# A change to a kernel

A Trainium2 kernel in raw Bass. Each change is traced through the code before it is run; then its result is given, and at the end why.

## The inputs

From the reference program:

~~~python
D_MODEL = 1024
BATCH = 1
SEQ = 256
DEPTH = 2
N_MIXERS = 4
NORM_EPS = 1e-6
Q_BLOCK = 128
ROPE_THETA = 10000.0
FFN_HIDDEN = -(-(8 * D_MODEL // 3) // 256) * 256
HEAD_DIM = 64
NSA_HEADS = D_MODEL // HEAD_DIM
NSA_GROUPS = 4
NSA_CMP_STRIDE = 16
NSA_CMP_LEN = 2 * NSA_CMP_STRIDE
NSA_CMP_HIDDEN = 4 * HEAD_DIM
NSA_SEL_LEN = 64
NSA_N_SEL = 16
NSA_N_LOCAL = 2
NSA_WINDOW = 512
NSA_IN = NSA_HEADS * HEAD_DIM + 6 * NSA_GROUPS * HEAD_DIM + 3 * NSA_HEADS
MLA_HEADS = D_MODEL // 64
MLA_Q_LORA = 3 * D_MODEL // 8
MLA_KV_LORA = D_MODEL // 4
MLA_NOPE = 64
MLA_ROPE = 32
MLA_V = 64
MLA_IN = MLA_Q_LORA + MLA_KV_LORA + MLA_ROPE
RET_HEADS = D_MODEL // 256
RET_QK = 256
RET_V = 2 * RET_QK
RET_CHUNK = 128
RET_IN = 2 * RET_HEADS * RET_QK + 2 * RET_HEADS * RET_V
SSD_INNER = 2 * D_MODEL
SSD_HEADDIM = 64
SSD_HEADS = SSD_INNER // SSD_HEADDIM
SSD_GROUPS = 4
SSD_STATE = 128
SSD_CONV = 4
SSD_CHUNK = 128
SSD_CONV_CH = SSD_INNER + 2 * SSD_GROUPS * SSD_STATE
~~~

The reference program's inputs, by name, type and shape:

~~~text
x: float32 [1, 256, 1024]
c: float32 [1, 1024]
positions: int32 [1, 256]
ada_w: float32 [2, 1024, 6144]
ada_b: float32 [2, 6144]
norm_mix: float32 [2, 1024]
norm_ffn: float32 [2, 1024]
ffn_w_in: float32 [2, 1024, 5632]
ffn_w_out: float32 [2, 2816, 1024]
nsa_w_in: float32 [1, 1024, 2608]
nsa_q_norm: float32 [1, 64]
nsa_k_norm: float32 [1, 3, 64]
nsa_cmp_pe: float32 [1, 2, 32, 64]
nsa_cmp_w1: float32 [1, 2, 2048, 256]
nsa_cmp_w2: float32 [1, 2, 256, 64]
nsa_w_out: float32 [1, 1024, 1024]
mla_w_in: float32 [1, 1024, 672]
mla_q_a_norm: float32 [1, 384]
mla_kv_a_norm: float32 [1, 256]
mla_w_q_b: float32 [1, 384, 1536]
mla_w_kv_b: float32 [1, 256, 2048]
mla_q_norm: float32 [1, 96]
mla_k_norm: float32 [1, 96]
mla_w_out: float32 [1, 1024, 1024]
ret_w_in: float32 [0, 1024, 6144]
ret_gn_w: float32 [0, 2048]
ret_w_out: float32 [0, 2048, 1024]
ssd_w_in: float32 [0, 1024, 5152]
ssd_conv_w: float32 [0, 4, 3072]
ssd_conv_b: float32 [0, 3072]
ssd_dt_bias: float32 [0, 32]
ssd_a_log: float32 [0, 32]
ssd_d: float32 [0, 32]
ssd_norm: float32 [0, 2048]
ssd_w_out: float32 [0, 2048, 1024]
~~~

## The kernel

This version passes the check below. Parts that the changes do not touch are left out, as marked.

~~~python
from contextlib import ExitStack
import numpy as np
import concourse.bass as bass
from concourse import mybir
F32 = mybir.dt.float32
F32R = mybir.dt.float32r
BF16 = mybir.dt.bfloat16
I32 = mybir.dt.int32
ACT = mybir.ActivationFunctionType
ALU = mybir.AluOpType
X = mybir.AxisListType.X
P = 128
S = 256
T = S // P
# ... lines 15 to 20 left out
H = 16
DH = 64
G = 4
R = H // G
STRIDE = 16
CLEN = 32
NCMP = S // STRIDE - 1
# ... lines 28 to 30 left out
QKV = H * DH + 6 * G * DH
NG = 3 * H
QL, KVL, ROT, NOPE = 384, 256, 32, 64
DQ = NOPE + ROT
QU = R * DQ
# ... lines 36 to 66 left out
U_KVC, U_KVS, U_KVW, U_QA, U_GATE, U_CMPK, U_QB, U_CMPV = range(8)
# ... lines 68 to 92 left out
T_P0 = _batches(2 * H, "act", "dve")
# ... lines 94 to 102 left out
T_P1 = _batches(H, "act", "dve")
# ... lines 104 to 110 left out
def trunk(nc, x_in, c_in, positions, ada_w, ada_b, norm_mix, norm_ffn, ffn_w_in, ffn_w_out,
# ... lines 112 to 115 left out
    with ctx:
        def sb(name, shape, dt, stack=ctx):
            return stack.enter_context(nc.sbuf_tensor(name, shape, dt))
        def sem(name):
            return ctx.enter_context(nc.semaphore(name))
# ... lines 121 to 126 left out
        st_hi = sb("st_hi", [P, KD, S], F32R)
        st_lo = sb("st_lo", [P, KD, S], F32R)
        compression = ExitStack()
        with compression:
            a_hi = sb("a_hi", [P, CM, G * CP], F32R, compression)
# ... lines 132 to 134 left out
        ident = sb("ident", [P, P], F32)
        ident_b = sb("ident_b", [P, P], BF16)
        ones = sb("ones", [P, P], F32)
        tri = sb("tri", [P, P], BF16)
        cmp_mask = sb("cmp_mask", [P, T, H // 2 * CP], BF16)
        cond = sb("cond", [P, KD], F32)
        gain_cols = sb("gain_cols", [P, 4, KD], F32)
        ada_cols = sb("ada_cols", [P, NSEG, KD], F32)
        scale_cols = sb("scale_cols", [P, 4, KD], F32)
        nsa_gains = sb("nsa_gains", [P, 4], F32)
        pe_cols = sb("pe_cols", [P, 2, CM], F32)
        w2 = sb("w2", [P, 2, CH // P, DH], F32)
        lat_gains = sb("lat_gains", [P, 5], F32)
        q_gain_row = sb("q_gain_row", [P, ROT], F32)
        k_gain_row = sb("k_gain_row", [P, ROT], F32)
        qk_gain_cols = sb("qk_gain_cols", [P, 2], F32)
        pos_i = sb("pos_i", [P, T], I32)
        inv = sb("inv", [P, ROT // 2], F32)
        cs = sb("cs", [P, 2, T, ROT // 2], F32)
        trig = sb("trig", [P, 3, T * ROT // 2], F32)
        stat = sb("stat", [P, 8, 32], F32)
        table_exp = sb("table_exp", [P, 1], F32)
        nmax = sb("nmax", [P, 4, 2], F32)
        sums = sb("sums", [P, 4, T * R], F32)
        coef = sb("coef", [P, 3, T * R], F32)
        lin = [ctx.enter_context(nc.psum_tensor(f"lin{n}", [P, 512], F32)) for n in range(4)]
        tp = [ctx.enter_context(nc.psum_tensor(f"tp{n}", [P, 512], F32)) for n in range(2)]
        sc = [ctx.enter_context(nc.psum_tensor(f"sc{n}", [P, 512], F32)) for n in range(2)]
        score = [sc[0], sc[1], lin[2], lin[3]]
        CMP_BANKS = [lin[2], lin[3], lin[0], lin[1]]
        nsa = ExitStack()
        with nsa:
# ... lines 167 to 173 stand in the diff
            gates = sb("gates", [P, T, NG], F32, nsa)
# ... lines 175 to 182 stand in the diff
        probc_t = scratch[:, 0:2 * 512].rearrange("p (b n) -> p b n", b=2)
        sc_t = z_flat[:, 3 * 512:4 * 512]
        ffn = ExitStack()
        with ffn:
            hid_hi = sb("hid_hi", [P, FK * S], F32R, ffn)
            hid_lo = sb("hid_lo", [P, FK * S], F32R, ffn)
            silu_a = sb("silu_a", [P, 2, T, HU], F32, ffn)
            hid = sb("hid", [P, 2, T, HU], F32, ffn)
        mla = ExitStack()
        with mla:
            proj1 = sb("proj1", [P, T, MLA_IN], F32, mla)
            q_tok = sb("q_tok", [P, T, H * DQ], F32, mla)
            k_tok = sb("k_tok", [P, T, H, DQ], F32, mla)
            v_tok = sb("v_tok", [P, T, H, DH], F32, mla)
            q_sq = sb("q_sq", [P, T, QU], F32, mla)
            cs_q = sb("cs_q", [P, 4, T, ROT // 2], F32, mla)
            q1_t = sb("q1_t", [P, H, S], F32, mla)
            k1_t = sb("k1_t", [P, H, S], F32, mla)
        q_flat = q_t[:].rearrange("p k s -> p (k s)")
        sq_keys = [q_flat[:, 1024:1536], q_flat[:, 1536:2048]]
        sq_queries = [q_flat[:, 0:1024], q_flat[:, 1024:2048]]
        q_squares = [tfull[:].rearrange("p b n -> p (b n)")[:, 0:T * QU].rearrange("p (t n) -> p t n", t=T),
                     q_sq[:]]
        kv_t = q_flat[:, 0:1024].rearrange("p (b n) -> p b n", b=2)
        o0 = kdup_o[:, :, :].rearrange("p t n -> p (t n)").rearrange("p (t n) -> p t n", t=T)
        q_tok_flat = q_tok[:, :, :].rearrange("p t n -> p (t n)")
        k_tok_flat = k_tok[:, :, :, :].rearrange("p t h d -> p (t h d)")
        o1 = q_tok_flat[:, 0:T * D].rearrange("p (t n) -> p t n", t=T)
        prob1 = k_tok_flat[:, 0:9 * P].rearrange("p (b n) -> p b n", b=3)
        prob1_t = k_tok_flat[:, 9 * P:15 * P].rearrange("p (b n) -> p b n", b=2)
        small_in = sem("small_in")
        x_in_done = sem("x_in_done")
# ... lines 215 to 222 left out
        tp_empty_act = sem("tp_empty_act")
        tp_empty_dve = sem("tp_empty_dve")
        tp_empty = {"act": tp_empty_act, "dve": tp_empty_dve}
# ... lines 226 to 256 left out
        scored = sem("scored")
# ... lines 258 to 262 left out
        cmp_added = sem("cmp_added")
        exped = sem("exped")
# ... lines 265 to 313 left out
        def weight_slot(b):
# ... lines 315 to 323 left out
            for first, c0 in NSA_UNITS.items():
# ... lines 325 to 352 left out
        smalls += [
            (nsa_gains[0:64, 0:1], nsa_q_norm.rearrange("l p -> p l")),
            (nsa_gains[64:128, 0:1], nsa_q_norm.rearrange("l p -> p l")),
            (nsa_gains[0:64, 1:4], nsa_k_norm[0].rearrange("b p -> p b")),
            (nsa_gains[64:128, 1:4], nsa_k_norm[0].rearrange("b p -> p b")),
# ... lines 358 to 421 left out
        def _(pool):
# ... lines 423 to 440 left out
            nc.gpsimd.memset(ident_b[:], 0.0)
            nc.gpsimd.memset(tri[:], 0.0)
            nc.gpsimd.memset(v_cmp[:], 0.0)
            link(nc.gpsimd.memset(cmp_mask[:], 0.0))
            for t in (ident, ident_b):
                nc.gpsimd.affine_select(out=t[:], in_=t[:], compare_op=ALU.not_equal, fill=1.0, base=0,
                                        pattern=[[-1, P]], channel_multiplier=1)
            nc.gpsimd.affine_select(out=tri[:], in_=tri[:], compare_op=ALU.is_ge, fill=MASKED,
                                    base=0, pattern=[[-1, P]], channel_multiplier=1)
            for t in range(T):
                last = nc.gpsimd.affine_select(
                    out=cmp_mask[:, t, :], in_=cmp_mask[:, t, :], compare_op=ALU.is_ge, fill=MASKED,
                    base=t * P - CLEN + 1, pattern=[[0, H // 2], [-STRIDE, CP]], channel_multiplier=1)
# ... lines 454 to 485 left out
        def _(act):
# ... lines 487 to 493 left out
            def high(s, i=None, landed_at=None):
# ... lines 495 to 499 left out
                nc.scalar.activation(part_of(w_hi, s), raw_part(s), ACT.Copy).then_inc(hi_ready, 1)
# ... lines 501 to 506 left out
            def squares_of_x(k, n, tiles=range(T)):
                for t in tiles:
# ... lines 509 to 515 left out
            def scaled_high(batch, k0, nk, scale, shift=None):
# ... lines 517 to 522 left out
                for k in range(nk):
                    src = tp[batch % 2][:, k * S:(k + 1) * S]
                    dst = tfull[:, parity, k * S:(k + 1) * S]
                    if shift is None:
                        ins = nc.scalar.activation(dst, src, ACT.Copy, scale=scale[:, k:k + 1])
                    else:
                        ins = nc.scalar.activation(dst, src, ACT.Identity, scale=scale[:, k:k + 1],
                                                   bias=shift[:, k:k + 1])
                link(ins)
                nc.scalar.activation(st_hi[:, k0:k0 + nk, :], tfull[:, parity, 0:nk * S].rearrange(
                    "p (k s) -> p k s", k=nk), ACT.Copy).then_inc(st_high, 1)
# ... lines 534 to 538 left out
            def high_from_tp(batch, dst):
                act.wait_ge(tp_filled, batch + 1)
                nc.scalar.activation(dst, tp[batch % 2][:], ACT.Copy).then_inc(st_high, 1)
            def output_high(batch0):
                for m, (k0, nk) in enumerate(PIECES):
                    act.wait_ge(tp_filled, batch0 + m + 1)
                    nc.scalar.activation(st_hi[:, k0:k0 + nk, :].rearrange("p k s -> p (k s)"),
                                         tp[(batch0 + m) % 2][:, 0:nk * S], ACT.Copy).then_inc(st_high, 1)
            def attention(n_items, item0, tp0, prob_b, prob_tb):
                for n in range(n_items + 2):
                    if n < n_items:
                        m = item0 + n
                        step, r = divmod(n, R)
                        act.wait_ge(maxed, m + 1)
                        if n >= 3:
                            act.wait_ge(tp_filled, tp0 + n - 2)
                        for t in range(T):
                            w = (t + 1) * P
                            c0 = t * P
                            e = nc.scalar.activation(
                                prob_b[:, n % 3, c0:c0 + w], score[n % 4][:, c0:c0 + w], ACT.Exp,
                                bias=nmax[:, n % 4, t:t + 1],
                                accum_out=sums[:, step % 4, t * R + r:t * R + r + 1])
                        e.then_inc(exped, 1)
                    if n >= 2 and TP_EMPTIED[tp0 + n - 2] == "act":
                        b = tp0 + n - 2
                        act.wait_ge(tp_filled, b + 1)
                        nc.scalar.activation(prob_tb[:, (n - 2) % 2, 0:3 * P], tp[b % 2][:, 0:3 * P],
                                             ACT.Copy).then_inc(tp_empty_act, 1)
            def feed_forward(up, down, unit0, tp0):
                def unit(u, i=None):
                    for q in range(4):
                        s = up + 4 * u + 4 + q
                        b = s // 2
                        if q == 2 and (u > 0 or i is not None):
                            batch = tp0 + u - 1
                            act.wait_ge(tp_filled, at(i, batch + 1, 2))
                            nc.scalar.activation(hid_hi[:, bass.ds(at(i, (u - 1) * 512, 1024), 512)],
                                                 tp[batch % 2][:], ACT.Copy).then_inc(st_high, 1)
# ... lines 578 to 613 left out
            def empty_unit(unit, s_end, dst, c0, n, sq=None):
                high_to(s_end + 4)
                unit_done(s_end)
                for t in range(T):
                    bank = lin[2 * (unit % 2) + t]
                    if sq is not None:
                        w = sq.shape[1] // T
                        nc.scalar.activation(sq[:, t * w:(t + 1) * w], bank[:, 0:w], ACT.Square)
                    ev = nc.scalar.activation(dst[:, t, c0:c0 + n], bank[:, 0:n], ACT.Copy)
                ev.then_inc(unit_empty_act, 1)
            def blocks_high(b):
                act.wait_ge(a_full, b + 1)
                nc.scalar.activation(a_hi[:].rearrange("p m c -> p (m c)"), scratch[:],
                                     ACT.Copy).then_inc(a_high, 1)
            def compressed_hidden(b, unit, s_end):
                high_to(s_end + 4)
                unit_done(s_end)
                nc.scalar.activation(tfull[:, 0, b * CH:(b + 1) * CH], lin[2 * (unit % 2)][:, 0:CH],
                                     ACT.Silu).then_inc(unit_empty_act, 1)
            def before_norm(s, k, column_halves=False):
                if not column_halves:
                    high_to(s + 2)
                squares_of_x(k, 0)
                squares_of_x(k, 1, [0])
                high_to(s + 2)
                squares_of_x(k, 1, [1])
                high_to(s + 4)
            empty_unit(U_KVC, KVC0 + 4, proj, 1024, 512)
            empty_unit(U_KVS, KVS0 + 4, proj, 1536, 512, sq_keys[0])
            for b in range(2):
                act.wait_ge(tp_filled, T_KVC + b + 1)
                nc.scalar.activation(kv_t[:, b, :], tp[(T_KVC + b) % 2][:], ACT.Copy).then_inc(tp_empty_act, 1)
                act.wait_ge(tp_empty_act, b + 1)
                for odd in range(2):
                    src = kv_t[64 * odd:64 * odd + 64, b, :].rearrange("p (j s) -> p j s", j=2)
                    act.dma_start(z[0:64, b, odd::2, :], src).then_inc(z_done, 16)
                    act.dma_start(z[64:128, b, odd::2, 0:S - 1], src[:, :, 1:S]).then_inc(z_done, 16)
            def keys_copied(b):
# ... lines 652 to 663 stand in the diff
                nc.scalar.activation(sc_t[:, b * 256:(b + 1) * 256], tp[batch % 2][:, 0:256],
                                     ACT.Copy).then_inc(tp_empty_act, 1)
            empty_unit(U_KVW, KVW0 + 4, proj, 2048, 512, sq_keys[1])
            keys_copied(0)
            blocks_high(0)
            act.wait_ge(z_done, 16 * 4 * 2)
            empty_unit(U_QA, QA0 + 4, proj, 0, 512, sq_queries[0])
            high_to(GATE0 + 2 + 4)
            unit_done(GATE0 + 2)
            nc.scalar.activation(gates_t[:], lin[2 * (U_GATE % 2)][0:NG, 0:S], ACT.Copy).then_inc(
                unit_empty_act, 1)
            high_to(QB0 + 2)
            keys_copied(1)
            compressed_hidden(0, U_CMPK, CMPK0 + 4)
            act.wait_ge(tp_filled, T_G + 1)
            nc.scalar.activation(gates[:].rearrange("p t n -> p (t n)"), tp[T_G % 2][:, 0:T * NG],
                                 ACT.Copy).then_inc(tp_empty_act, 1)
            blocks_high(1)
            act.wait_ge(xn_ready, T + 2)
            empty_unit(U_QB, QB0 + 4, proj, 512, 512, sq_queries[1])
            hidden_copied(0)
            compressed_hidden(1, U_CMPV, CMPV0 + 4)
            act.wait_ge(scale_in_gain, 1)
            for u in range(2):
                act.wait_ge(tp_filled, T_QB + u + 1)
                nc.scalar.activation(q_t[:, 4 + 2 * u:6 + 2 * u, :].rearrange("p k s -> p (k s)"),
                                     tp[(T_QB + u) % 2][:], ACT.Copy,
                                     scale=nsa_gains[:, 0:1]).then_inc(tp_empty_act, 1)
            hidden_copied(1)
            act.wait_ge(tp_empty_act, count_before(TP_EMPTIED, T_G + 1, "act"))
            nc.scalar.activation(gates[:], gates[:], ACT.Exp, scale=-1.0).then_inc(gate_exp, 1)
            for t in range(T):
                act.wait_ge(cmp_maxed, t + 1)
                nc.scalar.activation(tfull[:, t, :], tfull[:, t, :], ACT.Exp).then_inc(cmp_exped, 1)
            for t in range(T):
                act.wait_ge(tp_filled, T_PC + t + 1)
                nc.scalar.activation(probc_t[:, t, :], tp[(T_PC + t) % 2][:], ACT.Copy).then_inc(tp_empty_act, 1)
            attention(2 * H, 0, T_P0, prob, prob_t)
# ... lines 702 to 707 left out
            def latents(u, s_end, parts):
# ... lines 709 to 712 left out
                for t in range(T):
                    bank = lin[2 * ((U_IN1 + u) % 2) + t]
                    for first, last, col in parts:
                        junk = (2 * u + t) * 512 + first
                        nc.scalar.activation(scratch[:, junk:junk + last - first], bank[:, first:last],
                                             ACT.Square, accum_out=stat[:, 0, col + t:col + t + 1])
                    ev = nc.scalar.activation(proj1[:, t, c0:c0 + n], bank[:, 0:n], ACT.Copy)
                ev.then_inc(unit_empty_act, 1)
# ... lines 721 to 728 left out
            sq_view = scratch[:].rearrange("p (t h d) -> p t h d", t=T, h=H)
            for u in range(4):
                high_to(KVB1 + u + 1 + 4)
                unit_done(KVB1 + u + 1)
                for t in range(T):
                    kv = lin[2 * ((U_KVB1 + u) % 2) + t][:].rearrange("p (h d) -> p h d", d=2 * DH)
                    heads = slice(R * u, R * u + R)
                    nc.scalar.activation(k_tok[:, t, heads, 0:NOPE], kv[:, :, 0:NOPE], ACT.Copy)
                    nc.scalar.activation(sq_view[:, t, heads, :], kv[:, :, 0:NOPE], ACT.Square)
                    ev = nc.scalar.activation(v_tok[:, t, heads, :], kv[:, :, NOPE:], ACT.Copy)
                ev.then_inc(unit_empty_act, 1)
# ... lines 740 to 746 left out
            def heads_copied(batch, j, dst, which):
                act.wait_ge(tp_filled, batch + 1)
                nc.scalar.activation(dst[0:DQ, 2 * j:2 * j + 2, :].rearrange("p h s -> p (h s)"),
                                     tp[batch % 2][0:DQ, :], ACT.Copy,
                                     scale=qk_gain_cols[0:DQ, which:which + 1]).then_inc(tp_empty_act, 1)
            for u in range(4):
# ... lines 753 to 757 left out
                for t in range(T):
                    bank = lin[2 * ((U_QB1 + u) % 2) + t][:, 0:QU]
                    if u >= 2 and t == 0:
                        act.wait_ge(q_summed, u - 1)
                    nc.scalar.activation(q_squares[u % 2][:, t, :], bank, ACT.Square)
                    ev = nc.scalar.activation(q_tok[:, t, QU * u:QU * u + QU], bank, ACT.Copy)
                ev.then_inc(unit_empty_act, 1)
# ... lines 765 to 771 left out
            attention(H, 2 * H, T_P1, prob1, prob1_t)
# ... lines 773 to 777 left out
        def _(dve):
# ... lines 779 to 824 left out
            def scaled_low(k0, nk):
# ... lines 826 to 829 left out
                nc.vector.tensor_tensor(
                    st_lo[:, k0:k0 + nk, :], tfull[:, m % 2, 0:nk * S].rearrange("p (k s) -> p k s", k=nk),
# ... lines 832 to 838 left out
            def low_from_tp(batch, hi, lo, i=None):
                counts["st"] += 1
                dve.wait_ge(st_high, at(i, counts["st"], 2))
                nc.vector.tensor_tensor(lo, tp[batch % 2][:], hi.bitcast(F32), ALU.subtract).then_inc(st_ready, 1)
# ... lines 843 to 874 left out
            def attention(n_items, tp0, prob_tb, emit_step, finish_step=lambda k: None,
                          before=lambda n: None):
                for n in range(n_items + R + 3):
                    before(n)
                    if n < n_items:
                        m = counts["item"]
                        counts["item"] += 1
                        dve.wait_ge(scored, m + 1)
                        bank = score[n % 4]
                        nc.vector.tensor_reduce(nmax[:, n % 4, 0:1], bank[:, 0:P], X, ALU.max, negate=True)
                        nc.vector.tensor_reduce(nmax[:, n % 4, 1:2], bank[:, P:3 * P], X, ALU.max,
                                                negate=True).then_inc(maxed, 1)
                    if 2 <= n < n_items + 2 and TP_EMPTIED[tp0 + n - 2] == "dve":
                        b = tp0 + n - 2
                        dve.wait_ge(tp_filled, b + 1)
                        nc.vector.tensor_copy(prob_tb[:, (n - 2) % 2, 0:3 * P],
                                              tp[b % 2][:, 0:3 * P]).then_inc(tp_empty_dve, 1)
                    if n >= 2 * R and n % R == 0:
                        emit_step(n // R - 2)
                    if n >= 2 * R + 2 and n % R == 2:
                        finish_step(n // R - 2)
            def feed_forward(up, down, unit0, tp0, at_start=lambda: None, at_end=lambda: None):
                st0 = counts["st"]
                def unit(u, i=None):
                    for q in range(4):
                        s = up + 4 * u + 4 + q
                        if q == 2 and (u > 0 or i is not None):
                            batch = tp0 + u - 1
                            dve.wait_ge(st_high, at(i, st0 + u, 2))
                            cols = bass.ds(at(i, (u - 1) * 512, 1024), 512)
                            nc.vector.tensor_tensor(hid_lo[:, cols], tp[batch % 2][:],
                                                    hid_hi[:, cols].bitcast(F32),
                                                    ALU.subtract).then_inc(st_ready, 1)
                        low(s, i)
                    for t in range(T):
                        dve.wait_ge(silu_ready, at(i, silu0 + T * u + t + 1, 2 * T))
                        ins = nc.vector.tensor_tensor(hid[:, u % 2, t, :], silu_a[:, u % 2, t, :],
                                                      lin[2 * ((unit0 + u) % 2) + t][:, HU:2 * HU], ALU.mult)
                    ins.then_inc(unit_empty_dve, 1)
                silu0 = counts["silu"]
                for u in range(3):
                    unit(u)
                at_start()
                with dve.Fori(0, (FU - 5) // 2) as i:
                    unit(3, i)
                    unit(4, i)
                at_end()
                unit(FU - 2)
                unit(FU - 1)
                counts["silu"] = silu0 + T * FU
                made[0] = down + 4
                low_to(down + 5)
# ... lines 927 to 934 stand in the diff
            for a in range(2 * KD):
                pair, j = divmod(a, 4)
                part, seg = divmod(j, 2)
                slot, kt = 2 * pair + seg, 2 * pair + part
                dve.wait_ge(landed[slot % RING], 16 * (slot // RING + 1))
                chunk = raw[:, slot % RING, part * HALF:(part + 1) * HALF]
                acc = ada_acc[:, seg, :]
                if a < 2:
                    ins = nc.vector.tensor_scalar(acc, chunk, cond[:, kt:kt + 1], None, ALU.mult)
                else:
                    dve.wait_ge(ada_used, a - 1)
                    ins = nc.vector.scalar_tensor_tensor(acc, chunk, cond[:, kt:kt + 1], acc, ALU.mult,
                                                         ALU.add)
                ins.then_inc(ada_used, 1)
                if a == 2 * KD - 5:
                    normalise_x()
            ada_columns(0)
            ada_columns(1)
            dve.wait_ge(first_gain, 16)
            modulation(0, 1)
            modulated(0)
            dve.wait_ge(small_in, N_SMALL)
            nc.vector.tensor_scalar(nsa_gains[:, 0:1], nsa_gains[:, 0:1], float(DH ** -0.5), None,
                                    ALU.mult).then_inc(scale_in_gain, 1)
            dve.wait_ge(scale_in_gain, 1)
            def normed_keys(b, c0):
                link(nc.vector.tensor_reduce(stat[:, 0, 0:T * G], sq_keys[b].rearrange(
                    "p (n d) -> p n d", d=DH), X, ALU.add))
                reciprocal_roots(T * G, [(T * G, DH)])
                src = proj[:, :, c0:c0 + G * DH].rearrange("p t (g d) -> p t g d", g=G)
                dst = kdup_o[:, b, :].rearrange("p (t g u d) -> p t g u d", t=T, g=G, u=2)
                root = stat[:, 3, 0:T * G].rearrange("p (t g) -> p t g", t=T).unsqueeze(3).broadcast_to(
                    [P, T, G, DH])
# ... lines 968 to 970 left out
            def blocks(b):
                a_view = scratch[:].rearrange("p (m g c) -> p m g c", m=CM, g=G)
# ... lines 973 to 975 left out
                for g in range(G):
# ... lines 977 to 988 left out
            def scaled_copy(batch, dst, gain):
                dve.wait_ge(tp_filled, batch + 1)
                nc.vector.tensor_scalar(dst, tp[batch % 2][:], gain, None, ALU.mult).then_inc(tp_empty_dve, 1)
# ... lines 992 to 1019 left out
            for u in range(2):
                scaled_copy(T_QA + u, q_t[:, 2 * u:2 * u + 2, :].rearrange("p k s -> p (k s)"),
                            nsa_gains[:, 0:1])
# ... lines 1023 to 1027 left out
            nc.vector.tensor_copy(kc, tp[T_CK % 2][:, 0:DH]).then_inc(tp_empty_dve, 1)
# ... lines 1029 to 1036 left out
            for u in range(2):
                half_p = slice(64 * u, 64 * u + 64)
                ins = nc.vector.tensor_scalar(kc_t[half_p, u].rearrange("p g c -> p (g c)"),
                                              tp[T_KC % 2][half_p, 0:P], nsa_gains[half_p, 1:2], None, ALU.mult)
            ins.then_inc(tp_empty_dve, 1)
            dve.wait_ge(tp_filled, T_CV + 1)
            for g in range(G):
                ins = nc.vector.tensor_copy(v_cmp[CP * g:CP * g + CP, g, :],
                                            tp[T_CV % 2][CP * g:CP * g + CP, 0:DH])
# ... lines 1046 to 1049 left out
            for t in range(T):
# ... lines 1051 to 1055 left out
                nc.vector.tensor_tensor(tfull[:, t, :].rearrange("p (h c) -> p h c", c=CP), s4,
                                        mx.unsqueeze(2).broadcast_to([P, H, CP]),
# ... lines 1058 to 1061 left out
            gate_view = gates[:].rearrange("p t (g r u b) -> p t r u g b", g=G, u=2, b=3)
# ... lines 1063 to 1072 left out
            def compressed_output(n):
# ... lines 1074 to 1076 left out
                for t in range(T):
                    o_view = o0[:, t, :].rearrange("p (g r u d) -> p r u g d", g=G, u=2, d=DH)
                    for pair in range(2):
                        bank = CMP_BANKS[2 * t + pair]
                        dve.wait_ge(cmp_pv, 2 * t + pair + 1)
                        for u in range(2):
                            j = 2 * pair + u
                            cf = cstat[:, t, j * G:(j + 1) * G]
                            ins = nc.vector.tensor_tensor(
                                o_view[:, pair, u], bank[:, u * 256:(u + 1) * 256].rearrange(
                                    "p (g d) -> p g d", g=G),
                                cf.unsqueeze(2).broadcast_to([P, G, DH]), ALU.mult)
                        ins.then_inc(cmp_added, 1)
                dve.wait_ge(cmp_added, 4)
# ... lines 1091 to 1116 left out
            attention(2 * H, T_P0, prob_t, nsa_step, nsa_add, between_items)
            def odd_heads(u):
                batch = T_Q1 + 2 * u + 1
                dve.wait_ge(tp_filled, batch + 1)
                nc.vector.tensor_scalar(q1_t[0:DQ, R * u + 2:R * u + 4, :].rearrange("p h s -> p (h s)"),
                                        tp[batch % 2][0:DQ, :], qk_gain_cols[0:DQ, 0:1], None,
                                        ALU.mult).then_inc(tp_empty_dve, 1)
            def output_low(batch0):
                for m, (k0, nk) in enumerate(PIECES):
                    counts["st"] += 1
                    dve.wait_ge(st_high, counts["st"])
                    nc.vector.tensor_tensor(
                        st_lo[:, k0:k0 + nk, :].rearrange("p k s -> p (k s)"), tp[(batch0 + m) % 2][:, 0:nk * S],
# ... lines 1130 to 1154 left out
            for bits in (7, 8, 8):
                scale = 2.0 ** (bits - 1 - np.floor(np.log2(left)))
                piece = float(np.floor(left * scale) / scale)
# ... lines 1158 to 1218 left out
            nc.vector.tensor_copy(k_tok[:, :, :, NOPE:DQ], kr.unsqueeze(2).broadcast_to([P, T, H, ROT]))
            sq_view = scratch[:].rearrange("p (t h d) -> p t h d", t=T, h=H)
# ... lines 1221 to 1229 left out
            reciprocal_roots(T * H, [(T * H, NOPE)])
            low_to(QB1 + 6)
            k_nope = k_tok[:, :, :, 0:NOPE]
            nc.vector.tensor_tensor(k_nope, k_nope, k_roots.unsqueeze(3).broadcast_to([P, T, H, NOPE]),
# ... lines 1234 to 1267 left out
            def output_weights(n):
                if n % R == 1 and n < H:
                    low_to(OUT1 + n // R + 1)
            attention(H, T_P1, prob1_t, mla_step, before=output_weights)
# ... lines 1272 to 1285 left out
        def _(pe):
            xn = [0]
            def three(bank, a_h, a_l, w_h, w_l, first, last):
                nc.tensor.matmul(bank, a_h, w_h, start=first, stop=False)
                nc.tensor.matmul(bank, a_h, w_l, start=False, stop=False)
                return nc.tensor.matmul(bank, a_l, w_h, start=False, stop=last)
# ... lines 1292 to 1296 left out
            def emptied(batch):
                who = TP_EMPTIED[batch]
                empty = {"act": tp_empty_act, "dve": tp_empty_dve, "st": st_ready}[who]
# ... lines 1300 to 1303 left out
            def transposes(batch, pieces, rows=P):
                wait_tp(batch)
                for n, src in enumerate(pieces):
                    ins = nc.tensor.transpose(tp[batch % 2][0:rows, n * P:(n + 1) * P], src, ident[:])
                ins.then_inc(tp_filled, 1)
            def last_unit(unit, s0):
                wait_unit(unit)
                for tiles, slots in ((range(T), (0, 1)), ((0,), (2, 3)), ((1,), (2, 3))):
                    for q in slots:
                        s = s0 + q
                        pe.wait_ge(lo_ready, s + 1)
                        for j, k in enumerate(FOUR[q]):
                            for t in tiles:
# ... lines 1317 to 1320 left out
                        if tiles != (0,):
                            ins.then_inc(slot_used, 1)
                    if tiles == (0,):
# ... lines 1324 to 1348 left out
                k0, nk = PIECES[m]
                if k0 in (0, KD // 2):
                    next_tokens()
                transposes(batch0 + m, [scratch[:, t * D + k * P:t * D + (k + 1) * P]
                                        for k in range(k0, k0 + nk) for t in range(T)])
            def o_batch(o):
                def batch(batch0, m):
                    k0, nk = PIECES[m]
                    transposes(batch0 + m, [o[:, t, k * P:(k + 1) * P] for k in range(k0, k0 + nk)
                                            for t in range(T)])
                return batch
            def st_wait(batch0, batch):
                def wait(k):
                    for m, (k0, nk) in enumerate(PIECES):
                        if k == k0:
                            pe.wait_ge(st_ready, stationary_number(batch0) + m + 1)
                            if m + 2 < len(PIECES):
                                batch(batch0, m + 2)
                return wait
            def wait_acc(seg):
                pe.wait_ge(acc_pool, seg - 1)
                pe.wait_ge(ada_out, seg)
            def reduce_columns(seg):
                if seg >= 2:
                    wait_acc(seg)
                for k in range(KD):
                    ins = nc.tensor.matmul(sc[seg % 2][:, k:k + 1], ada_acc[:, seg % 2, k * P:(k + 1) * P],
                                           ones[:, 0:1], start=(seg >= 2), stop=(seg >= 2 or k == KD - 1))
                ins.then_inc(ada_red, 1)
            def reduce_row(seg):
                wait_acc(seg)
                for n in range(2):
                    ins = nc.tensor.matmul(sc[n][:], ones[:], ada_acc[:, seg % 2, 512 * n:512 * n + 512],
# ... lines 1382 to 1401 stand in the diff
                        transposes(tp0 + i, [prob_b[:, i % 3, j * P:(j + 1) * P] for j in range(3)])
                    if n >= 3:
                        i = n - 3
                        step, r = divmod(i, R)
                        pe.wait_ge(*emptied(tp0 + i))
                        if r == 0 and step >= 2:
                            pe.wait_ge(pv_empty, step0 + step - 1)
                        bank = lin[step % 2]
                        pt = prob_tb[:, i % 2, :]
                        nc.tensor.matmul(bank[:, r * DH:(r + 1) * DH], pt[:, 0:P], v_of(i, 0),
                                         start=True, stop=True)
                        lo = (R + r) * DH
                        nc.tensor.matmul(bank[:, lo:lo + DH], pt[:, P:2 * P], v_of(i, 0), start=True, stop=False)
                        ins = nc.tensor.matmul(bank[:, lo:lo + DH], pt[:, 2 * P:3 * P], v_of(i, 1),
                                               start=False, stop=True)
                        if r == R - 1:
                            ins.then_inc(pv_done, 1)
            def feed_forward(up, down, unit0, tp0, tp_h, at_start=lambda: None, at_end=lambda: None,
                             in_down=lambda: None):
                hid0 = stationary_number(tp0)
                wait_st = st_wait(tp_h, x_batch)
                def one(u, i=None):
                    wait_unit(unit0 + u, i)
                    for q in range(4):
                        s = up + 4 * u + q
                        pe.wait_ge(lo_ready, at(i, s + 1, 8))
                        for j in range(2):
                            k = 2 * q + j
                            if u == 0 and i is None:
                                wait_st(k)
                            for t, (ah, al) in enumerate(stationary(k)):
                                ins = three(lin[2 * ((unit0 + u) % 2) + t][:], ah, al,
                                            w_hi[:, s % RING, 512 * j:512 * j + 512],
# ... lines 1435 to 1438 left out
                def hidden(u, i=None):
# ... lines 1440 to 1443 left out
                    for n in range(4):
                        k, t = divmod(n, 2)
                        ins = nc.tensor.transpose(tp[batch % 2][:, n * P:(n + 1) * P],
# ... lines 1447 to 1457 left out
                def down_product(k, ns, tiles=range(T)):
                    for t in tiles:
                        c0 = k * S + t * P
# ... lines 1461 to 1529 left out
            def compressed(b, batch, hidden_batch):
                pe.wait_ge(*emptied(hidden_batch))
                wait_tp(batch)
                for k in range(2):
                    ins = nc.tensor.matmul(tp[batch % 2][:, 0:DH], sc_t[:, (2 * b + k) * P:(2 * b + k + 1) * P],
# ... lines 1535 to 1540 left out
            for k in range(KD):
# ... lines 1542 to 1546 left out
                bank = lin[2 * (U_GATE % 2)][0:NG, 0:S]
                nc.tensor.matmul(bank, wh, st_hi[:, k, :], start=(k == 0), stop=False)
                nc.tensor.matmul(bank, wl, st_hi[:, k, :], start=False, stop=False)
                ins = nc.tensor.matmul(bank, wh, st_lo[:, k, :], start=False, stop=(k == KD - 1))
# ... lines 1551 to 1555 left out
            for t in range(T):
                ins = nc.tensor.transpose(tp[T_G % 2][:, t * NG:(t + 1) * NG], gates_t[:, t * P:(t + 1) * P],
# ... lines 1558 to 1567 left out
            transposed_queries(1, T_QB)
            reduce_row(2)
            transposed_hidden(1, T_SCV)
            next_tokens()
            transposes(T_KC, [scratch[:, 2 * DH:4 * DH]])
            compressed(1, T_CV, T_SCV)
            pe.wait_ge(*emptied(T_KC))
            for t in range(T):
                nc.tensor.matmul(lin[t][:].rearrange("p (u c) -> p u c", u=2), ident_b[:],
                                 cmp_mask[:, t, :].unsqueeze(1).broadcast_to([P, 2, H // 2 * CP]),
                                 start=True, stop=False)
                out_view = lin[t][:].rearrange("p (r u g c) -> p r u g c", r=2, u=2, g=G)
                for pair in range(R // 2):
                    for g in range(G):
                        ins = nc.tensor.matmul(out_view[:, pair, :, g, :],
                                               q_t[:, 2 * g + pair, t * P:(t + 1) * P], kc_t[:, :, g, :],
                                               start=False, stop=(pair == 1 and g == G - 1))
                ins.then_inc(cmp_scored, 1)
                if t == 0:
                    reduce_columns(3)
            pe.wait_ge(ada_out, 4)
            def compressed_values(n):
                if n == 2:
                    for t in range(T):
                        pe.wait_ge(cmp_exped, t + 1)
                        transposes(T_PC + t, [tfull[:, t, j * P:(j + 1) * P] for j in range(4)])
                    for j in range(8):
                        t, pair, u = j // 4, j // 2 % 2, j % 2
                        if j % 4 == 0:
                            pe.wait_ge(*emptied(T_PC + t))
                        ins = nc.tensor.matmul(CMP_BANKS[j // 2][:, u * 256:(u + 1) * 256],
                                               probc_t[:, t, (j % 4) * P:(j % 4 + 1) * P],
                                               v_cmp[:].rearrange("p g d -> p (g d)"), start=True, stop=True)
                        if u == 1:
                            ins.then_inc(cmp_pv, 1)
                if n in (2, 3):
                    pe.wait_ge(cmp_added, n - 1 if n == 2 else 4)
            def item_head(n):
                step, r = divmod(n, R)
                g, b = divmod(step, 2)
# ... lines 1608 to 1622 stand in the diff
            unit(U_OUT0, OUT0, FOUR, 512, stationary, st_wait(T_O0, o_batch(o0)))
            reduce_columns(4)
            last_unit(U_OUT0 + 1, OUT0 + 4)
            reduce_row(5)
            for m in range(2):
                x_batch(T_HF0, m)
            feed_forward(UP0, DOWN0, U_UP0, T_HID0, T_HF0, lambda: reduce_columns(6),
                         lambda: reduce_columns(7), lambda: reduce_row(8))
            reduce_columns(9)
            for m in range(2):
                x_batch(T_H1, m)
            unit(U_IN1, IN1, FOUR, KVL + ROT, stationary, st_wait(T_H1, x_batch))
            def latent_transposes(m):
                k0, nk = LATENTS[m]
                transposes(T_CQ + m, [proj1[:, t, k * P:(k + 1) * P] for k in range(k0, k0 + nk)
                                      for t in range(T)])
            def key_value_latent(k):
                if k == 6:
                    next_tokens()
                    latent_transposes(0)
            unit(U_IN1 + 1, INB1, FOUR, QL, stationary, key_value_latent)
            reduce_columns(10)
            pe.wait_ge(*emptied(T_CQ))
            for u in range(4):
                if u == 2:
                    next_tokens()
                    latent_transposes(1)
                    latent_transposes(2)
                unit(U_KVB1 + u, KVB1 + u, [[3, 4]], 512, stationary)
            def key_transposes(first, last):
                for j in range(first, last):
                    transposes(T_K1 + j, [k_tok[:, t, h, :] for h in (2 * j, 2 * j + 1)
                                          for t in range(T)], DQ)
# ... lines 1656 to 1674 left out
            attention(H, 2 * H, T_P1, 8,
                      lambda n, t: q1_t[:, n, t * P:(t + 1) * P],
                      lambda n, tiles: k1_t[:, n, 0:tiles * P],
# ... lines 1678 to 1691 left out
def kernel(**inputs):
# ... lines 1693 to 1701 left out
    args.append(nc.dram_tensor("out_0_dram", (1, S, D), F32, kind="ExternalOutput").ap())
# ... lines 1703 to 1705 left out
~~~

## The check

Each version is built for the chip and then run in the instruction-level simulator with its race detector on. The run must end, and the outputs must be finite and agree with the reference within bounds. A version can fail by a data race, a semaphore race, a deadlock, NaN or inf, wrong values, a read of memory that it has not written, or a refusal by the build. The simulator fills memory that was never written with NaN and refuses most reads of bytes that still belong to an earlier tile.

## Change 1, to the kernel above

~~~diff
--- before.py
+++ after.py
@@ -167,7 +167,7 @@
             proj = sb("proj", [P, T, QKV], F32, nsa)
             kdup_o = sb("kdup_o", [P, 2, T * G * 2 * DH], F32, nsa)
             q_t = sb("q_t", [P, H // 2, S], F32, nsa)
-            k_even = sb("k_even", [P, 2, G, S], F32, nsa)
+            k_pair = sb("k_pair", [P, 2, G, S], F32, nsa)
             z = sb("z", [P, 2, G, S], F32, nsa)
             a_lo = sb("a_lo", [P, CM, G * CP], F32R, nsa)
             kc_t = sb("kc_t", [P, 2, G, CP], F32, nsa)
@@ -175,8 +175,6 @@
             gates_t = sb("gates_t", [NG, S], F32, nsa)
             v_cmp = sb("v_cmp", [P, G, DH], F32, nsa)
             cstat = sb("cstat", [P, 3, H], F32, nsa)
-            k_odd = sb("k_odd", [P, 2, G, S], F32, nsa)
-            k_t = [k_even, k_odd]
         z_flat = z[:].rearrange("p b g s -> p (b g s)")
         prob = z_flat[:, 0:9 * P].rearrange("p (b n) -> p b n", b=3)
         prob_t = z_flat[:, 9 * P:15 * P].rearrange("p (b n) -> p b n", b=2)
@@ -652,12 +650,9 @@
                 for m in range(2):
                     batch = T_K + 2 * b + m
                     act.wait_ge(tp_filled, batch + 1)
-                    for u in range(2):
-                        half_p = slice(64 * u, 64 * u + 64)
-                        ev = nc.scalar.activation(
-                            k_t[u][half_p, b, 2 * m:2 * m + 2, :].rearrange("p g s -> p (g s)"),
-                            tp[batch % 2][half_p, :], ACT.Copy, scale=nsa_gains[half_p, 2 + b:3 + b])
-                    ev.then_inc(tp_empty_act, 1)
+                    nc.scalar.activation(
+                        k_pair[:, b, 2 * m:2 * m + 2, :].rearrange("p g s -> p (g s)"),
+                        tp[batch % 2][:], ACT.Copy, scale=nsa_gains[:, 2 + b:3 + b]).then_inc(tp_empty_act, 1)
             def hidden_copied(b):
                 batch = (T_SCK, T_SCV)[b]
                 act.wait_ge(tp_filled, batch + 1)
@@ -927,8 +922,6 @@
                 counts["st"] = st0 + FU - 1
                 low_from_tp(tp0 + FU - 1, hid_hi[:, (FU - 1) * 512:FU * 512], hid_lo[:, (FU - 1) * 512:FU * 512])
             nc.vector.memset(qk_gain_cols[NOPE:P], 1.0)
-            nc.vector.memset(k_even[64:128], 0.0)
-            nc.vector.memset(k_odd[0:64], 0.0)
             nc.vector.memset(kc_t[64:128, 0], 0.0)
             nc.vector.memset(kc_t[0:64, 1], 0.0)
             dve.wait_ge(cond_ready, 1)
@@ -1382,20 +1375,25 @@
                                            start=True, stop=True)
                 ins.then_inc(ada_red, 1)
             def attention(n_items, item0, tp0, step0, q_of, k_of, v_of, prob_b, prob_tb,
-                          before=lambda n: None):
+                          before=lambda n: None, abreast=1):
+                def scores(n0):
+                    items = range(n0, n0 + abreast)
+                    if n0 + abreast > 4:
+                        pe.wait_ge(exped, item0 + n0 + abreast - 4)
+                    for t in range(T):
+                        w = (t + 1) * P
+                        for n in items:
+                            nc.tensor.matmul(score[n % 4][:, t * P:t * P + w], q_of(n, t), k_of(n, t + 1),
+                                             start=True, stop=(t == 0), skip_group_check=True)
+                    for n in items:
+                        for t in range(T):
+                            ins = nc.tensor.matmul(score[n % 4][:, 2 * t * P:(2 * t + 1) * P], ident_b[:],
+                                                   tri[:], start=False, stop=True, skip_group_check=True)
+                        ins.then_inc(scored, 1)
                 for n in range(n_items + 3):
                     before(n)
-                    if n < n_items:
-                        if n >= 4:
-                            pe.wait_ge(exped, item0 + n - 3)
-                        bank = score[n % 4]
-                        for t in range(T):
-                            w = (t + 1) * P
-                            nc.tensor.matmul(bank[:, t * P:t * P + w], q_of(n, t), k_of(n, t + 1),
-                                             start=True, stop=False)
-                            ins = nc.tensor.matmul(bank[:, 2 * t * P:(2 * t + 1) * P], ident_b[:], tri[:],
-                                                   start=False, stop=True)
-                        ins.then_inc(scored, 1)
+                    if n < n_items and n % abreast == 0:
+                        scores(n)
                     if 2 <= n < n_items + 2:
                         i = n - 2
                         pe.wait_ge(exped, item0 + i + 1)
@@ -1608,15 +1606,17 @@
                 return g, b, R * g + r
             def nsa_q(n, t):
                 g, b, h = item_head(n)
-                return q_t[:, h // 2, t * P:(t + 1) * P]
+                u = 64 * (h % 2)
+                return q_t[u:u + 64, h // 2, t * P:(t + 1) * P]
             def nsa_k(n, tiles):
                 g, b, h = item_head(n)
-                return k_t[h % 2][:, b, g, 0:tiles * P]
+                u = 64 * (h % 2)
+                return k_pair[u:u + 64, b, g, 0:tiles * P]
             def nsa_v(n, t):
                 g, b, h = item_head(n)
                 c0 = 1792 + 512 * b + g * DH
                 return proj[:, t, c0:c0 + DH]
-            attention(2 * H, 0, T_P0, 0, nsa_q, nsa_k, nsa_v, prob, prob_t, compressed_values)
+            attention(2 * H, 0, T_P0, 0, nsa_q, nsa_k, nsa_v, prob, prob_t, compressed_values, 2)
             pe.wait_ge(o_steps, 8)
             for m in range(2):
                 o_batch(o0)(T_O0, m)
~~~

### Trace

1. The hunks in order.
- SBUF: `k_even` is renamed `k_pair`, same shape `[P, 2, G, S]`. `k_odd` and `k_t` go.
- ACT `keys_copied`: two half-partition copies per batch become one full 128-partition copy into `k_pair`, with scale `nsa_gains[:, 2 + b:3 + b]`. It still makes one `tp_empty_act` increment per batch.
- DVE: the memsets of `k_even[64:128]` and `k_odd[0:64]` go.
- PE `attention`: new `abreast` and new `scores(n0)`. Order of score and mask matmuls, start/stop flags, the `exped` wait and the `scored` increments change. Banks are `score[n % 4]` = sc0, sc1, lin2, lin3.
- PE `nsa_q`, `nsa_k`: 64-partition slices at 0 or 64. The NSA call passes `abreast=2`; the MLA call keeps 1.

2. SBUF and names. One [128, 2, 4, 256] fp32 buffer, 8 KiB per partition, leaves the allocation, so space cannot fail. The uses of `k_t` in the diff are all replaced. Closed.

3. Who writes all of `k_pair`? For b in 0..1 and m in 0..1 the copy writes `[:, b, 2*m:2*m+2, :]` on all partitions: 2*256 = 512 columns, the width of a `tp` bank. All b and g are covered. Do partitions 64..127 hold the right keys? `kdup_o` has a `u=2` axis beside d=64, so the keys are laid out twice and the transposed rows 64..127 repeat rows 0..63; the old code already took k_odd's keys from that half. The gain rows are loaded for 0:64 and 64:128 into columns 1:4. No reader needs the zeros any more, since each operand spans only its own half. Closed by those loads and the full write.

4. Are the operands legal? For n even, r is even and h = 4g + r is even, so u = 0; for n odd, u = 64. `q_t[u:u+64, ...]` and `k_pair[u:u+64, ...]` start at the same partition, 0 or 64, with K = 64 and N = 128 or 256. The Trainium skill's TensorE page puts row tile positions at the start partitions of the SBUF operands, 0/32/64/96. Two row tiles of one tiling mode may not write one bank and quadrant at once: items n0 and n0+1 use different banks, so adjacent 64-row matmuls are apart. Legal.

5. The `exped` wait. Banks of n0 and n0+1 were held by n0-4 and n0-3, so `exped` must count items 0..n0-3, which is n0-2. The code waits for n0 + 2 - 4 = n0 - 2, when n0 + 2 > 4. n0=0 and 2: no wait, first use of the four banks by this loop. n0=4: wait 2, items 0 and 1. n0=30: wait 28, items 0..27. With abreast 1 the value is n0 - 3 as before. Closed.

6. Can it lock up? At n=4 PE needs exp of item 1, which needs `maxed` 2 and no transposes. At n=6 it needs exp of item 3, whose ACT wait is `tp_filled` >= tp0 + 1, the transposes of item 0, issued by PE at n=2. In general scores(n) needs exp of n-3, which needs transposes of n-6, issued at n-4. `scored` runs at most one item earlier than before and each item still adds one, in order: 32 in all. No cycle on these edges.

7. The first use of lin2 and lin3 as score banks: who reads them before? `CMP_BANKS = [lin[2], lin[3], lin[0], lin[1]]`. In `compressed_values(2)` PE writes the compressed outputs: j=0,1 go to lin2, j=2,3 to lin3, then lin0 and lin1, with `cmp_pv` after each pair. DVE's `compressed_output` reads for t=0: pair 0 from lin2, then `cmp_added` becomes 1; pair 1 from lin3, then `cmp_added` becomes 2; t=1 reads lin0, lin1 and reaches 4.
PE then runs `pe.wait_ge(cmp_added, n - 1 if n == 2 else 4)`: at n=2 the wait is 1, at n=3 it is 4. In the earlier version item 2 (lin2) followed the wait for 1, and item 3 (lin3) followed the wait for 4. Now `before(2)` waits only for 1, and `scores(2)` has items 2 and 3, banks `score[2]` = lin2 and `score[3]` = lin3.

8. Does anything else hold PE back before it writes lin3? `scores(2)` tests 2 + 2 > 4, which is false, so there is no `exped` wait. The operands q_t and k_pair were written earlier. The first loop issues item 2 at t=0 into lin2, then item 3 at t=0 into lin3 columns 0..127 with start=True. At that time `cmp_added` is guaranteed only 1, which DVE posts when lin2's two multiplies finish; DVE's two reads of 256 columns from lin3 come after that increment. The wait for 4 is met only in `before(3)`, after the writes.
So PE's write of lin3 and DVE's read of lin3 are unordered. The instruction that posts 1 is immediately followed, on DVE, by the lin3 reads, while PE is one short matmul away from writing lin3. The PSUM page names such a TensorE write beside a VectorE read of one bank and quadrant a collision. The first fault is here.

9. Do the other banks fare better? sc0 and sc1 are used at n=0 after `pe.wait_ge(ada_out, 4)`, as before. lin0 and lin1 as PV banks are first written at n=3, after the wait for 4. Those close.

10. The accumulation flags. For one item the new order is: t=0 score into 0:128, start=True; t=1 score into 128:384, start=True; then mask t=0 into 0:128, start=False; mask t=1 into 256:384, start=False. Does the second start=True matter to columns 0:128? The PSUM page says a first matmul clears the written bits of the whole 2 KiB bank in the quadrants it writes. All 128 output partitions are written, so the bits of 0:128 are clear after the t=1 score. The t=0 mask then overwrites rather than adds: scores of query tile 0 become 0 or `MASKED`, independent of q and k. The earlier order issued the t=0 mask before the t=1 start, so it added. The t=1 mask still adds, as no start follows it. `skip_group_check=True` does not alter the bits.
This is finite and wrong: uniform causal weights over the first 128 tokens in every NSA item, and the MLA call with `abreast=1` goes through the same order. It shows only in the outputs, at the comparison.

11. Weighing. Two independent faults remain. The lin3 race occurs at items 2 and 3 of the NSA loop, on an ordering that no printed wait supplies; the detector meets it during the run. The lost tile-0 scores are certain, yet are found only when outputs are compared at the end, after a run that the race report would already have failed. Sizes, operands, `exped` counts and progress close. The forecast is a data race on PSUM bank lin3 between the PE score of item 3 and DVE's read of the compressed output, with wrong values next in line.

Verdict before the run: it fails with a data race (chance of passing: 2 in 100).

### Result

The version failed with a data race.

~~~text
PsumBankConflict: PSUM bank conflict (core 0): PE WRITE(lin3) and the earlier DVE READ(lin3) both use PSUM bank 3, partitions 0-31, and nothing orders them: the earlier instruction is DVE instruction #193 and engine PE is only synchronized with DVE instructions through #191.
Prior Instruction I-2449 : DVE TensorTensor out=[dt.float32@kdup_o_set+192:[[2048, 128], [256, 4], [1, 64]]] in=[dt.float32@lin3_set+256:[[512, 128], [1, 256]], dt.float32@cstat_set+12:[[48, 128], [1, 4], [0, 64]]] op=AluOpType.mult  update:S[cmp_added]++1
Current Instruction I-4282 :  PE Matmult out=[dt.float32@lin3_set:[[512, 128], [1, 128]]] in=[dt.float32@k_pair_set+131072:[[2048, 64], [1, 128]], dt.float32@q_t_set+131328:[[2048, 64], [1, 128]]] start_tensor_calc=True stop_tensor_calc=True tile_size=(64, 128) tile_position=(64, 0) 
~~~

## Trying a fix

Step 8 found it: DVE #193 is the second lin3 read (+256) of t=0, pair 1, posting `cmp_added` 2; I-4282 is item 3's first score, while PE had synchronized through #191, which posts 1. `before(2)` must wait for 2. Step 10's lost written bits are mended too.

~~~diff
--- before.py
+++ after.py
@@ -1385,5 +1385,5 @@
                         for n in items:
                             nc.tensor.matmul(score[n % 4][:, t * P:t * P + w], q_of(n, t), k_of(n, t + 1),
-                                             start=True, stop=(t == 0), skip_group_check=True)
+                                             start=(t == 0), stop=False, skip_group_check=True)
                     for n in items:
                         for t in range(T):
@@ -1600,5 +1600,5 @@
                             ins.then_inc(cmp_pv, 1)
                 if n in (2, 3):
-                    pe.wait_ge(cmp_added, n - 1 if n == 2 else 4)
+                    pe.wait_ge(cmp_added, n if n == 2 else 4)
             def item_head(n):
                 step, r = divmod(n, R)
~~~

Count 2 follows both lin2 and both lin3 reads; all four `cmp_pv` posts precede the wait, so DVE can reach it. With one start per bank, the t=1 score overwrites cleared columns 128:384 and both masks then add, in the NSA and MLA loops alike. The risks are the simulator's handling of a start=False score on cleared bits, and a left-out line that ties `compressed_output` to a later item. Both look small. Chance of passing: 88 in 100.

The patched version passed the check.

The patched version passed; it was not run on a chip. The pass confirms the two hunks together: the wait for 2 orders item 3 behind both lin3 reads, and a single start per bank keeps tile 0's scores. No run tested the flag hunk alone. Item 2, which needs only count 1, gives up its overlap with the lin3 reads. That `compressed_output` is not tied to a later item was a guess at left-out lines, and the run ended as it supposes.

## Why change 1 failed

The deciding rule is on the Trainium skill's PSUM page: a TensorE write and a VectorE read of one bank and quadrant need an order. The chip does not arbitrate; an overlap raises `PSUM_COLLISION` and the reader mostly gets wrong data, so a run on a chip would go wrong when the two overlap. Before the change, item 3 was issued at n=3, behind the wait for 4.

The same page gives the rule of the second fault: a matmul with the start flag clears the written bits of its whole bank in the quadrants it writes, and a later one without the flag overwrites where the bit is clear. Before the change, each tile's mask was added before the next tile's start, which protected the sum.

The trace in hindsight. Steps 7 and 8 decided it, naming the bank, the item and the DVE read that the message reports.

Step 9 is false in "lin0 and lin1 as PV banks are first written at n=3": `bank = lin[step % 2]` with i = n - 3 gives lin0 at n=3 and lin1 at n=7. Its conclusion holds, as both follow the wait for 4. Step 11's "at items 2 and 3" is too wide: item 2 writes only lin2, behind the wait for 1, and item 3 alone writes lin3.

Step 3 leans on left-out transposes for the duplicated keys; the patched version keeps `k_pair` and passed, which supports it in the simulator.

Step 10's second fault was not run separately. The patched version lacks it: `start=(t == 0)` leaves tile 0's bits set for its mask.

To carry over. When a loop issues two items per trip, recheck each wait placed per trip: before its first write to each bank, the second item's included, the trip must be ordered after that bank's earlier readers on other engines.
